# A change to a kernel

A Trainium2 kernel in raw Bass. Each change is traced through the code before it is run; then its result is given, and at the end why.

## The inputs

From the reference program:

~~~python
D_MODEL = 1024
BATCH = 1
SEQ = 256
DEPTH = 1
DEC_BATCH = 1
DEC_SEQ = 1024
PAST_LEN = 128
D_MIX = D_MODEL
POOL_WIDTH = D_MIX // 2
POOL_WINDOWS = (2, 4, 8, 16)
POOL_GROUP = POOL_WIDTH // len(POOL_WINDOWS)
MLSTM_WIDTH = D_MIX - POOL_WIDTH
MLSTM_HEADS = 4
MLSTM_HEAD_DIM = MLSTM_WIDTH // MLSTM_HEADS
CHUNK = 128
N_GATE_COLS = 4 * MLSTM_HEADS
OFF_POOL = 0
OFF_Q = OFF_POOL + POOL_WIDTH
OFF_K = OFF_Q + MLSTM_WIDTH
OFF_V = OFF_K + MLSTM_WIDTH
OFF_O = OFF_V + MLSTM_WIDTH
OFF_G = OFF_O + MLSTM_WIDTH
P_IN = OFF_G + N_GATE_COLS
N_GROUPS = 4
EXPERTS_PER_GROUP = 8
N_EXPERTS = N_GROUPS * EXPERTS_PER_GROUP
TOP_K_INNER = 2
D_EXPERT = D_MODEL // 2
MOE_BLOCK = 128
EPS = 1e-6
kernel_name = "hymba_pool_mlstm_hmoe_encoder"
_drawn_inputs = setup_inputs
def setup_inputs(seed: int = 0) -> dict:
    key = jax.random.key(seed)
    ks = jax.random.split(key, 20)
    f32 = jnp.float32
    nrm = lambda k, shape, s: jax.random.normal(k, shape, f32) * s
    H = MLSTM_HEADS
    i_bias = nrm(ks[6], (DEPTH, 2 * H), 0.1)
    f_bias = jnp.tile(jnp.linspace(3.0, 6.0, H, dtype=f32), 2)[None, :] + nrm(ks[7], (DEPTH, 2 * H), 0.1)
    return {
        "x_prompt": nrm(ks[0], (BATCH, SEQ, D_MODEL), 1.0),
        "x_sample": nrm(ks[1], (DEC_BATCH, DEC_SEQ, D_MODEL), 1.0),
        "norm1_g": 1.0 + nrm(ks[2], (DEPTH, D_MODEL), 0.05),
        "w_in": nrm(ks[3], (DEPTH, D_MODEL, P_IN), D_MODEL ** -0.5),
        "pool_w": nrm(ks[4], (DEPTH, len(POOL_WINDOWS), POOL_GROUP, POOL_GROUP), POOL_GROUP ** -0.5),
        "pool_scale": 1.0 + nrm(ks[5], (DEPTH, POOL_WIDTH), 0.1),
        "gate_b": jnp.concatenate([i_bias, f_bias], axis=-1),
        "head_norm_g": 1.0 + nrm(ks[8], (DEPTH, MLSTM_WIDTH), 0.05),
        "w_out": nrm(ks[9], (DEPTH, D_MIX, D_MODEL), D_MIX ** -0.5),
        "norm2_g": 1.0 + nrm(ks[10], (DEPTH, D_MODEL), 0.05),
        "router_group_w": nrm(ks[11], (DEPTH, D_MODEL, N_GROUPS), D_MODEL ** -0.5),
        "router_group_b": nrm(ks[12], (DEPTH, N_GROUPS), 0.01),
        "router_expert_w": nrm(ks[13], (DEPTH, D_MODEL, N_GROUPS, EXPERTS_PER_GROUP), D_MODEL ** -0.5),
        "router_expert_b": nrm(ks[14], (DEPTH, N_GROUPS, EXPERTS_PER_GROUP), 0.01),
        "expert_w_gate": nrm(ks[15], (DEPTH, N_EXPERTS, D_MODEL, D_EXPERT), D_MODEL ** -0.5),
        "expert_w_up": nrm(ks[16], (DEPTH, N_EXPERTS, D_MODEL, D_EXPERT), D_MODEL ** -0.5),
        "expert_w_down": nrm(ks[17], (DEPTH, N_EXPERTS, D_EXPERT, D_MODEL), D_EXPERT ** -0.5),
        "final_norm_g": 1.0 + nrm(ks[18], (D_MODEL,), 0.05),
    }
def setup_inputs(seed=0):
    import zlib
    import numpy as np
    out = dict(_drawn_inputs(seed))
    spreads = {}
    factors = {'router_group_b': 3.399, 'router_expert_b': 3.554}
    for name, (base, spread) in spreads.items():
        noise = np.random.default_rng([zlib.crc32(name.encode()), seed]).standard_normal(out[name].shape)
        drawn = base * np.exp(spread * noise) if base else spread * noise
        out[name] = __import__('jax').numpy.asarray(drawn.astype(out[name].dtype))
    for name, factor in factors.items():
        out[name] = (out[name] * factor).astype(out[name].dtype)
    return out
~~~

## The kernel

This version passes the check below. Parts that the changes do not touch are left out, as marked.

~~~python
from contextlib import ExitStack
import numpy as np
import concourse.bass as bass
from concourse import mybir
F32 = mybir.dt.float32
F32R = mybir.dt.float32r
BF16 = mybir.dt.bfloat16
I32 = mybir.dt.int32
ALU = mybir.AluOpType
ACT = mybir.ActivationFunctionType
AX = mybir.AxisListType
P = 128
# ... lines 13 to 15 left out
def build(nc, x_prompt, x_sample, norm1_g, w_in, pool_w, pool_scale, gate_b, head_norm_g, w_out,
# ... lines 17 to 21 left out
    NT = T // P
    C0 = S0 // P
    KD = D // P
    NG = pool_w.shape[1]
    WINDOWS = (2, 4, 8, 16)
    H = head_norm_g.shape[1] // P
    PW, MW = NG * P, H * P
# ... lines 29 to 35 left out
    SEGS = [(0, 512), (512, 512), (1024, 256)]
    assert (NT, KD, NG, H, KF, E) == (10, 8, 4, 4, 4, 32) and D == 1024
# ... lines 38 to 40 left out
    pooled_dram = nc.dram_tensor("pooledT", (PW, T), F32).ap()
    ogate_dram = nc.dram_tensor("ogateT", (MW, T), F32).ap()
# ... lines 43 to 59 left out
    edge = const("edge", [P, NG, 16])
    wpool = const("wpool", [P, NG, P])
    pscale = const("pscale", [P, NG])
    hgain = const("hgain", [P, H])
# ... lines 64 to 75 left out
    hstat = const("hstat", [P, 2, NT, H])
# ... lines 77 to 98 left out
    qT = at("qT", Q0, [P, H, T], F32)
    kT = at("kT", Q0 + 20 * KB, [P, H, T], F32)
    v = at("v", Q0 + 40 * KB, [P, NT, H, P + 1], F32)
    PADW = 8 + S0 + 8 + S1 + 8
    pos = [8, 16 + S0]
    u_ext = at("u_ext", Q0, [P, NG, PADW], F32)
    ps_a = at("ps_a", Q0 + 4 * NG * PADW, [P, PADW], F32)
    ps_b = at("ps_b", Q0 + 4 * (NG + 1) * PADW, [P, PADW], F32)
    A0 = Q0 + 4 * (NG + 2) * PADW
# ... lines 108 to 113 left out
    V0 = Q0 + 40 * KB + 4 * NT * H * (P + 1)
# ... lines 115 to 117 left out
    h_fb = at("h_fb", X0, [P, 2, NT, MW], F32)
    wo_hi = at("wo_hi", X0 + 40 * KB, [P, KD, D], F32R)
    state = at("state", X0 + 72 * KB, [P, 2, H, P + 1], F32)
# ... lines 121 to 138 left out
    og = at("og", X0 + 76 * KB, [P, 2, H, P], F32)
# ... lines 140 to 167 left out
    psum = nc.alloc_psum_tensor("psum", [P, 8, 512], F32)
# ... lines 169 to 171 left out
    with ctx:
# ... lines 173 to 179 left out
        pool_step, consts_done, bias_zero, edges_done, gate_slot_zero = (
            sem(n) for n in ("pool_step", "consts_done", "bias_zero", "edges_done", "gate_slot_zero"))
        sq_done, root_done, xn_done, xt_ready, xhi_done, xlo_done = (
            sem(n) for n in ("sq_done", "root_done", "xn_done", "xt_ready", "xhi_done", "xlo_done"))
        pads_zero, whi_done, wlo_done, proj_ready, act_took, gates_took, v_took = (
            sem(n) for n in ("pads_zero", "whi_done", "wlo_done", "proj_ready", "act_took", "gates_took", "v_took"))
# ... lines 186 to 189 left out
        kq_ready, nm_ready, uk_done, wgt_done, s_done, qi_done, kv_ready, rdn_done, state_done, h_done = (
            sem(n) for n in ("kq_ready", "nm_ready", "uk_done", "wgt_done", "s_done", "qi_done", "kv_ready", "rdn_done", "state_done", "h_done"))
        wo_load = [sem(f"wo_load{i}") for i in range(2)]
        wohi_done, wolo_done = sem("wohi_done"), sem("wolo_done")
        c_in = [sem(f"c_in{i}") for i in range(2)]
        g2_in = sem("g2_in")
        xc_in = [sem(f"xc_in{i}") for i in range(2)]
        hsum_done, hss_done, hroot_done, hrecip_done, hn_done, hT_ready, mixf_done, mixhi_done, mixlo_done = (
            sem(n) for n in ("hsum_done", "hss_done", "hroot_done", "hrecip_done", "hn_done", "hT_ready", "mixf_done",
                             "mixhi_done", "mixlo_done"))
        out_ready, x1_done, x1root_done, xn2_done, xn2T_ready, xn2T_done, logits_ready, logits_taken = (
            sem(n) for n in ("out_ready", "x1_done", "x1root_done", "xn2_done", "xn2T_ready", "xn2T_done", "logits_ready",
                             "logits_taken"))
        xn2_out = [sem(f"xn2_out{i}") for i in range(2)]
        list_out = [sem(f"list_out{i}") for i in range(2)]
        chosen_done, rank_ready, slots_done, count_ready, rounds_done, wexp_done, wts_done = (
            sem(n) for n in ("chosen_done", "rank_ready", "slots_done", "count_ready", "rounds_done", "wexp_done",
                             "wts_done"))
        e_load = [sem(f"e_load{i}") for i in range(NST)]
        row_load = [sem(f"row_load{i}") for i in range(2)]
        gx_load = [sem(f"gx_load{i}") for i in range(2)]
        ehi_done, elo_done, piece_used, row_done, rows_copied, ext_ready, exhi_done, exlo_done = (
            sem(n) for n in ("ehi_done", "elo_done", "piece_used", "row_done", "rows_copied",
                             "ext_ready", "exhi_done", "exlo_done"))
        sg_done, h_ready, ht_ready, hthi_done, htlo_done, y_left, y_right, y_out, row_step = (
            sem(n) for n in ("sg_done", "h_ready", "ht_ready", "hthi_done", "htlo_done", "y_left", "y_right", "y_out",
                             "row_step"))
        f_in = [sem(f"f_in{i}") for i in range(NT)]
        f_out, gf_in, f_sum, f_root, f_done = sem("f_out"), sem("gf_in"), sem("f_sum"), sem("f_root"), sem("f_done")
# ... lines 219 to 238 stand in the diff
            if n < 4:
                return
            m = n - 4
            if m < NPROJ and proj[m][0] == "g":
                eng.wait_ge(gates_took, proj[m][2] + 1)
            elif m < NPROJ and proj[m][0] == "o":
                eng.wait_ge(ev_full, place["o", proj[m][1] - O, proj[m][2]] + 1)
            elif m < NPROJ:
                eng.wait_ge(act_took, act_results(m + 1))
            else:
                eng.wait_ge(v_took, m - NPROJ + 1)
        ring = []
        for n, (kind, m, s) in enumerate(proj):
            if kind == "o":
                ring.append(("o", m - O, s))
            for g in mixer_after.get(n, ()):
                ring += [("a", g, s2) for s2 in range(len(SEGS))]
        place = {key: i for i, key in enumerate(ring)}
        def chunk_of(step, back):
            if not back:
                return step
            return C0 - 1 - step if step < C0 else NT - 1 - (step - C0)
        NU = 4 * NT
        def unit(n):
            step, pair, d = n // 4, n // 2 % 2, n % 2
            return step, pair, d, chunk_of(step, d)
        def complete_after(t):
            return 4 * (C0 if t < C0 else max(t, NT - 1 + C0 - t) + 1)
# ... lines 267 to 287 left out
        def _(sp):
            def slice_in(m):
                if m >= 2:
                    sp.wait_ge(wlo_done, m - 1)
                if m == G:
                    sp.wait_ge(gate_slot_zero, 1)
                    for blk in range(4):
                        c = GATES + H * blk
                        sp.dma_start(w_st[:, m % 2, :, 32 * blk:32 * blk + H],
                                     w_in[0, :, c:c + H].rearrange("(p k) n -> p k n", k=KD)).then_inc(w_load[m % 2], 16)
                    return
                first = max(x for x in COL if x <= m)
                c = COL[first] + (m - first) * P
# ... lines 301 to 304 left out
            for dst, src in (
# ... lines 306 to 312 left out
            ):
                sp.dma_start(dst, src).then_inc(consts_in, 16)
            sp.wait_ge(bias_zero, 1)
            for d in range(2):
                for kind in range(2):
                    c = kind * 2 * H + d * H
                    sp.dma_start(gbias[32 * d:32 * d + H, kind:kind + 1],
                                 gate_b[0:1, c:c + H].rearrange("a h -> h a")).then_inc(consts_in, 16)
            for m in range(2, NSL):
                slice_in(m)
            for i in range(KD):
                if i < 2:
                    sp.wait_ge(wlo_done, NSL)
# ... lines 326 to 334 left out
            for i, t in enumerate(order):
                if i >= 2:
                    sp.wait_ge(mixlo_done, i - 1)
                sp.dma_start(mixf[:, i % 2, 0:NG, :], pooled_dram[:, t * P:(t + 1) * P]
# ... lines 339 to 342 left out
            def piece_in(piece, src, d2):
# ... lines 344 to 346 left out
                sp.dma_start(dst if d2 else dst.rearrange("p a n -> p (a n)"), src).then_inc(e_load[slot], 16)
# ... lines 348 to 385 left out
        def _(pool):
# ... lines 387 to 396 left out
            pool.memset(epsc[:, :], EPS).then_inc(consts_done, 1)
            pool.memset(onec[:, :], 1.0).then_inc(consts_done, 1)
            pool.wait_ge(pool_step, 1)
            pool.affine_select(out=ident[:, :], in_=ident[:, :], compare_op=ALU.not_equal, fill=1.0, base=0,
                               pattern=[[-1, P]], channel_multiplier=1).then_inc(consts_done, 1)
            for t in range(3, NT):
                x_in_tile(t)
            pool.memset(zero_row[:, :], 0.0).then_inc(consts_done, 1)
            pool.memset(onesb[:, :], 1.0).then_inc(consts_done, 1)
# ... lines 406 to 409 left out
            pool.affine_select(out=identb[:, :], in_=identb[:, :], compare_op=ALU.not_equal, fill=1.0, base=0,
                               pattern=[[-1, P]], channel_multiplier=1).then_inc(consts_done, 1)
            for d, sign in enumerate((1, -1)):
                pool.affine_select(out=maskb[:, d, :], in_=maskb[:, d, :], compare_op=ALU.is_ge, fill=MASKED, base=0,
                                   pattern=[[sign, P]], channel_multiplier=-sign).then_inc(consts_done, 1)
            pool.affine_select(out=laterb[:, :], in_=laterb[:, :], compare_op=ALU.is_ge, fill=0.0, base=-1,
                               pattern=[[1, P]], channel_multiplier=-1).then_inc(consts_done, 1)
# ... lines 417 to 421 left out
            pool.iota(rowval[:, :, :], pattern=[[T, 2], [P, NT]], base=0, channel_multiplier=1).then_inc(consts_done, 1)
# ... lines 423 to 427 left out
            pool.tensor_copy(ramp[:, :], ramp_i[:, 0:EPG]).then_inc(consts_done, 1)
            pool.tensor_copy(ebase[:, :], ramp_i[:, EPG:EPG + E]).then_inc(consts_done, 1)
            pool.dma_start(list_dram.rearrange("(q n) a -> q (n a)", q=80), sentinel[:, :]).then_inc(list_set, 16)
            for i, (kind, c, s) in enumerate(ring):
                a, n = SEGS[s]
                dram = ogate_dram if kind == "o" else pooled_dram
# ... lines 434 to 481 left out
            n_half = load_half_steps(pool)
            with pool.Fori(1, n_half) as j:
                list_in(2 * j + 1, 1)
                rows_in(2 * j + 1, 1)
                rows_out(2 * j - 2, 0)
                list_in(2 * j + 2, 0)
                rows_in(2 * j + 2, 0)
                rows_out(2 * j - 1, 1)
            rows_out(2 * n_half - 2, 0)
            rows_out(2 * n_half - 1, 1)
        @block.tensor
        def _(pe):
            def product3(out, a, b, start, stop):
                (a_hi, a_lo), (b_hi, b_lo) = a, b
                pe.matmul(out, a_hi, b_hi, start=start, stop=False)
                pe.matmul(out, a_hi, b_lo, start=False, stop=False)
                return pe.matmul(out, a_lo, b_hi, start=False, stop=stop)
            def picks(r):
                return row_picks[:, r:r + 1].broadcast_to([P, P])
            def one_row(row):
                return ident[0:64, row:row + 1].broadcast_to([64, P])
            def x_transposes(t):
                pe.wait_ge(xn_done, t + 1)
                if t >= 2:
                    pe.wait_ge(xlo_done, t - 1)
                for k in range(KD):
                    last = pe.transpose(psum[:, 4 + 2 * (t % 2) + k // 4, (k % 4) * P:(k % 4 + 1) * P],
                                        xn[:, t % 2, k:D:KD], ident[:, :])
                last.then_inc(xt_ready, 1)
# ... lines 511 to 516 stand in the diff
                    j = 3 * g + s - 4
                    if j >= 0:
                        pe.wait_ge(ev_full, place["a", j // 3, j % 3] + 1)
                    out = psum[:, 4 + (3 * g + s) % 4, :]
                    a, n = SEGS[s]
                    parts = [(0, 0, S0), (S0, 1, a + n - S0)] if s == 0 else [(0, 1, n)]
                    for col, seq, m in parts:
                        first = pos[seq] + a + col - (S0 if seq else 0)
                        last = pe.matmul(out[:, col:col + m], wpool[:, g, :], u_ext[:, g, first:first + m],
                                         start=True, stop=True)
                    last.then_inc(mixer_ready, 1)
            pe.wait_ge(consts_in, 16 * 11)
            for n, (kind, m, s) in enumerate(proj):
                a, length = SEGS[s]
                pe.wait_ge(wlo_done, m + 1)
                pe.wait_ge(xlo_done, (a + length) // P)
                bank_free(pe, n)
                for k in range(KD):
# ... lines 535 to 542 stand in the diff
                    pe.wait_ge(ev_full, place["a", NG - 1, 2] + 1)
                    pe.wait_ge(rows_ready, 1)
                    for c in range(NT):
                        for kind, row in enumerate((g_m, g_i, g_b)):
                            o = (c % 3) * 108 + kind * 36
                            last = pe.transpose(psum[:, 4 + c // 3, o:o + 36], row[0:36, c * P:(c + 1) * P],
                                                ident[0:36, 0:36])
                    last.then_inc(turned, 1)
                    for r in range(2 * H):
                        last = pe.matmul(psum[:, 7, 256 + r * NT:256 + (r + 1) * NT], one_row(32 * (r // H) + r % H), mlast[:, :],
                                         start=True, stop=True)
                    last.then_inc(dec_ready, 1)
            for t in range(NT):
                n = NPROJ + t
                if t == 0:
                    pe.wait_ge(wlo_done, NSL)
                bank_free(pe, n)
                for k in range(KD):
                    tok = slice(t * P, (t + 1) * P)
                    last = product3(psum[:, n % 4, :], (xT_hi[:, k, tok], xT_lo[:, k, tok]),
                                    (w_hi[:, :, k, :], w_lo[:, :, k, :]), k == 0, k == KD - 1)
                last.then_inc(proj_ready, 1)
            def unit_scores(n):
                step, pair, d, ck = unit(n)
                tok = slice(ck * P, (ck + 1) * P)
                heads = (2 * pair, 2 * pair + 1)
                if n >= 2:
                    pe.wait_ge(qi_done, n - 1)
                for hh_, h in enumerate(heads):
# ... lines 572 to 576 left out
                for hh_, h in enumerate(heads):
                    out = psum[:, 4 * d + 1, hh_ * P:(hh_ + 1) * P]
                    pe.matmul(out, identb[:, :], maskb[:, d, :], start=True, stop=False)
                    pe.matmul(out, picks(d * H + h), negm[:, tok], start=False, stop=True)
                for hh_, h in enumerate(heads):
                    last = pe.matmul(psum[:, 4 * d + 1, (2 + hh_) * P:(3 + hh_) * P],
                                     picks(d * H + h), e_inter[:, tok], start=True, stop=True)
# ... lines 584 to 609 left out
            def h_transposes(i):
# ... lines 611 to 613 left out
                for k in range(H):
# ... lines 615 to 653 left out
            pe.wait_ge(consts_done, N_CONST)
# ... lines 655 to 723 left out
            last_i = 2 * n_half - 1
            down(lambda c: last_piece(last_i, c), last_i)
        @block.scalar
        def _(act):
            steps = [0]
            def link(ins):
                steps[0] += 1
                ins.then_inc(act_step, 1)
                act.wait_ge(act_step, steps[0])
            def w_part(m):
                act.wait_ge(w_load[m % 2], 16 * (m // 2 + 1 + (3 if m >= G and m % 2 == G % 2 else 0)))
                if m >= 4:
                    act.wait_ge(proj_ready, last_use[m - 4])
                act.activation(w_hi[:, m % 4, :, :], w_st[:, m % 2, :, :], ACT.Copy).then_inc(whi_done, 1)
            def x_part(t):
                act.wait_ge(xt_ready, t + 1)
                b = 4 + 2 * (t % 2)
                for half in range(2):
                    ins = act.activation(xT_hi[:, 4 * half:4 * half + 4, t * P:(t + 1) * P],
                                         psum[:, b + half, :].rearrange("p (k n) -> p k n", k=4), ACT.Copy)
                ins.then_inc(xhi_done, 1)
            def ring_slot(i):
                if i >= 4:
                    act.wait_ge(ev_out[i % 4], 16 * (i // 4))
            def take(n):
                kind, m, s = proj[n]
                a, length = SEGS[s]
                src = psum[:, n % 4, 0:length]
# ... lines 752 to 761 stand in the diff
                    ring_slot(i)
                    act.activation(ev[:, i % 4, 0:length], src, ACT.Sigmoid).then_inc(ev_full, 1)
                elif kind == "k":
                    if m == K and s == 0:
                        act.wait_ge(dec_ready, 1)
                        act.activation(g_e[:, :], g_e[:, :], ACT.Exp).then_inc(e_inter_exp, 1)
                        act.wait_ge(e_inter_exp, 1)
                        act.activation(e_inter[0:64, :], g_e[:, :], ACT.Copy).then_inc(e_inter_hi, 1)
                        act.wait_ge(e_inter_done, 1)
# ... lines 771 to 779 stand in the diff
                    act.activation(g_e[:, :], g_e[:, :], ACT.Ln, bias=onec[0:64, :], scale=1.0).then_inc(g_ln, 1)
                for g in mixer_after.get(n, ()):
                    for s2 in range(len(SEGS)):
                        i = place["a", g, s2]
                        ring_slot(i)
                        act.wait_ge(mixer_ready, 3 * g + s2 + 1)
                        act.activation(ev[:, i % 4, 0:SEGS[s2][1]], psum[:, 4 + (3 * g + s2) % 4, 0:SEGS[s2][1]],
                                       ACT.Copy, scale=pscale[:, g:g + 1]).then_inc(ev_full, 1)
            act.wait_ge(consts_done, 2)
            for t in range(NT):
                act.wait_ge(x_load[t % 3], 16 * (t // 3 + 1))
                act.activation(junk[:, :], x_in[:, t % 3, :], ACT.Square,
                               accum_out=stat[:, 0, t:t + 1]).then_inc(sq_done, 1)
# ... lines 793 to 805 stand in the diff
            act.wait_ge(turned, 1)
            act.wait_ge(dec_ready, 1)
            for b in range(4):
                cs = min(3, NT - 3 * b)
                for kind in range(3):
                    for d in range(2):
                        src = psum[:, 4 + b, 0:cs * 108].rearrange("p (c r) -> p c r", c=cs)
                        o = kind * 36 + 32 * d
                        act.activation(cols[:, 3 * b:3 * b + cs, kind, d * H:(d + 1) * H], src[:, :, o:o + H],
                                       ACT.Exp if kind else ACT.Copy)
            act.activation(decay[:, :, :], psum[:, 7, 256:256 + 2 * H * NT].rearrange("p (r c) -> p r c", r=2 * H),
                           ACT.Exp).then_inc(cols_done, 1)
            for t in range(NT):
                act.wait_ge(proj_ready, NPROJ + t + 1)
                src = psum[:, (NPROJ + t) % 4, :].rearrange("p (h n) -> p h n", h=H)
                if t == 0:
                    act.wait_ge(v_ones, 1)
                act.activation(v[:, t, 0:H - 1, 0:P], src[:, 1:H, :], ACT.Copy)
                act.activation(v[:, t, H - 1, 0:P], src[:, 0, :], ACT.Copy).then_inc(v_took, 1)
            for i in range(4):
                act.wait_ge(ev_out[i], 16 * len(ring[i::4]))
            act.wait_ge(cols_done, 1)
            def head_squares(i):
                t = order[i]
                act.wait_ge(hsum_done, i + 1)
                for h in range(H):
                    ins = act.activation(h_fb[:, 1, t, h * P:(h + 1) * P], h_fb[:, 0, t, h * P:(h + 1) * P],
                                         ACT.Square, accum_out=hstat[:, 0, i, h:h + 1])
                ins.then_inc(hss_done, 1)
            squared = 0
            for n in range(NU):
# ... lines 837 to 843 left out
                for hh_ in range(2):
                    r = d * H + 2 * pair + hh_
                    ins = act.activation(uk[:, d, hh_, :], psum[:, 4 * d, hh_ * P:(hh_ + 1) * P], ACT.Copy,
# ... lines 847 to 851 left out
                for hh_ in range(2):
                    r = d * H + 2 * pair + hh_
# ... lines 854 to 856 left out
                if n % 4 == 3 and step < KD:
                    i = step
                    act.wait_ge(wo_load[i % 2], 16 * (i // 2 + 1))
                    act.activation(wo_hi[:, i, :], w_st[:, i % 2, :, :].rearrange("p k n -> p (k n)"),
                                   ACT.Copy).then_inc(wohi_done, 1)
            def head_roots(first, stop):
                act.wait_ge(hss_done, stop)
                act.activation(hstat[:, 1, first:stop, :], hstat[:, 0, first:stop, :], ACT.Sqrt, bias=epsc[:, :],
                               scale=1.0 / P).then_inc(hroot_done, 1)
            def norm_heads(i):
# ... lines 867 to 869 left out
                for h in range(H):
                    ins = act.activation(h_fb[:, 0, t, h * P:(h + 1) * P], h_fb[:, 0, t, h * P:(h + 1) * P], ACT.Copy,
                                         scale=hstat[:, 1, i, h:h + 1])
                ins.then_inc(hn_done, 1)
            def mix_hi_part(i):
# ... lines 875 to 877 left out
                act.activation(mix_hi[:, i % 2, :, :], mixf[:, i % 2, :, :], ACT.Copy).then_inc(mixhi_done, 1)
# ... lines 879 to 885 left out
            def xn2T_part(i):
# ... lines 887 to 889 left out
                for half in range(2):
                    ins = act.activation(xn2T[:, 4 * half:4 * half + 4, :],
                                         psum[:, 5 + half, :].rearrange("p (k n) -> p k n", k=4), ACT.Copy)
# ... lines 893 to 915 left out
            def hi_part(piece):
# ... lines 917 to 919 left out
                act.activation(e_hi[:, r, :, :], e_st[:, slot, :, :], ACT.Copy).then_inc(ehi_done, 1)
            def ex_hi_part(i, b):
                act.wait_ge(ext_ready, i + 1)
                for half in range(2):
                    ins = act.activation(ex_hi[:, b, 4 * half:4 * half + 4, :],
                                         psum[:, 2 + half, :].rearrange("p (k n) -> p k n", k=4), ACT.Copy)
                ins.then_inc(exhi_done, 1)
            def ht_hi_part(i):
                act.wait_ge(ht_ready, i + 1)
                act.activation(ht_hi[:, :, :], psum[:, 6, :].rearrange("p (k n) -> p k n", k=KF),
                               ACT.Copy).then_inc(hthi_done, 1)
            def y_half(i, b, whole):
                act.wait_ge(piece_used, whole)
                act.activation(yo[:, b, 0:512], psum[:, 4, :], ACT.Copy).then_inc(y_left, 1)
# ... lines 934 to 979 left out
        def _(dve):
# ... lines 981 to 985 left out
            def w_part(m):
                dve.wait_ge(whi_done, m + 1)
                dve.tensor_tensor(w_lo[:, m % 4, :, :], w_st[:, m % 2, :, :], w_hi[:, m % 4, :, :].bitcast(F32),
                                  ALU.subtract).then_inc(wlo_done, 1)
                if m == G - 2:
                    dve.wait_ge(wlo_done, m + 1)
                    dve.memset(w_st[:, G % 2, :, :], 0.0).then_inc(gate_slot_zero, 1)
            def x_part(t):
                dve.wait_ge(xhi_done, t + 1)
                b = 4 + 2 * (t % 2)
                for half in range(2):
                    k = slice(4 * half, 4 * half + 4)
                    ins = dve.tensor_tensor(xT_lo[:, k, t * P:(t + 1) * P],
                                            psum[:, b + half, :].rearrange("p (k n) -> p k n", k=4),
                                            xT_hi[:, k, t * P:(t + 1) * P].bitcast(F32), ALU.subtract)
                ins.then_inc(xlo_done, 1)
            for first, width in ((0, 8), (pos[0] + S0, 8), (pos[1] + S1, 8)):
                ins = dve.memset(u_ext[:, :, first:first + width], 0.0)
            ins.then_inc(pads_zero, 1)
            dve.wait_ge(g1_in, 16)
            for t in range(NT):
                dve.wait_ge(root_done, t + 1)
                link(dve.reciprocal(stat[:, 1, t:t + 1], stat[:, 1, t:t + 1]))
                if t >= 2:
                    dve.wait_ge(xt_ready, t - 1)
                dve.scalar_tensor_tensor(out=xn[:, t % 2, :], in0=x_in[:, t % 3, :], scalar=stat[:, 1, t:t + 1],
                                         in1=g1_b[:, :], op0=ALU.mult, op1=ALU.mult).then_inc(xn_done, 1)
                if t >= 1:
                    x_part(t - 1)
                if 2 <= t < 6:
                    w_part(t - 2)
# ... lines 1017 to 1023 stand in the diff
                lo, hi, cur = 1, PADW, 0
                while 2 * r < w:
                    lo, hi = lo + r, hi - r
                    link(dve.tensor_tensor(bufs[1 - cur][:, lo:hi], bufs[cur][:, lo - r:hi - r],
                                           bufs[cur][:, lo + r:hi + r], ALU.add))
                    cur, r = 1 - cur, 2 * r
                sums = bufs[cur]
                for seq, length in enumerate((S0, S1)):
                    for c, e in ((pos[seq], 0), (pos[seq] + length - 8, 8)):
                        ins = dve.tensor_tensor(sums[:, c:c + 8], sums[:, c:c + 8], edge[:, g, e:e + 8], ALU.mult)
                link(ins)
                for seq, length in enumerate((S0, S1)):
                    a = pos[seq]
                    ins = dve.scalar_tensor_tensor(out=u_ext[:, g, a:a + length], in0=sums[:, a:a + length],
                                                   scalar=1.0 / w, in1=u_ext[:, g, a:a + length],
                                                   op0=ALU.mult, op1=ALU.subtract)
                ins.then_inc(pooled, 1)
            def by_direction(fn):
                fn(slice(0, 32), slice(0, T), slice(0, T))
                ins = None
                for a, b in ((0, S0), (S0, T)):
                    rev = slice(b - 1, a - 1 if a else None, -1)
                    ins = fn(slice(32, 64), slice(a, b), rev)
                return ins
            def turn(dst, src):
                return by_direction(lambda r, o, i: dve.tensor_copy(dst[r, o], src[r, i]))
            def ends(x):
                return x[:, :].rearrange("p (c n) -> p c n", n=P)[:, :, P - 1]
            def starts(x):
                return x[:, :].rearrange("p (c n) -> p c n", n=P)[:, :, 0]
            def per_chunk(x):
                return x[:, :].unsqueeze(2).broadcast_to([64, NT, P])
            def chunked(x):
                return x[:, :].rearrange("p (c n) -> p c n", n=P)
            def gates_in(s, n):
                a, length = SEGS[s]
                dve.wait_ge(proj_ready, n + 1)
                if s == 0:
                    dve.wait_ge(consts_in, 16 * 11)
                dve.tensor_scalar(g_i[:, a:a + length], psum[0:64, n % 4, 0:length], gbias[:, 0:1], None, ALU.add)
                dve.tensor_scalar(g_f[:, a:a + length], psum[64:P, n % 4, 0:length], gbias[:, 1:2], None,
                                  ALU.add).then_inc(gates_took, 1)
            def gate_rows():
                dve.wait_ge(g_ln, 1)
                link(dve.scalar_tensor_tensor(out=g_f[:, :], in0=g_f[:, :], scalar=0.0, in1=g_e[:, :],
                                              op0=ALU.min, op1=ALU.subtract))
                turn(g_b, g_f)
                link(turn(g_e, g_i))
                for c in range(NT):
# ... lines 1073 to 1078 stand in the diff
                b_end, move = ends(g_f), starts(g_b)
                dve.tensor_copy(move[:, 1:C0], b_end[:, 0:C0 - 1])
                link(dve.tensor_copy(move[:, C0 + 1:NT], b_end[:, C0:NT - 1]))
                for a, b in ((0, S0), (S0, T)):
                    ins = dve.tensor_tensor_scan(g_m[:, a:b], g_b[:, a:b], g_e[:, a:b], 0.0, ALU.add, ALU.max)
                link(ins)
                m_end = ends(g_m)
                for a, b in ((0, C0), (C0, NT)):
                    dve.tensor_tensor(mprev[:, a + 1:b], m_end[:, a:b - 1], b_end[:, a:b - 1], ALU.add)
                link(dve.tensor_copy(mlast[:, :], m_end))
                dve.wait_ge(consts_done, 3)
                dve.wait_ge(list_set, 16)
                link(by_direction(lambda r, o, i: dve.tensor_scalar(negm[r, o], g_m[r, i], -1.0, None, ALU.mult)))
                by_direction(lambda r, o, i: dve.scalar_tensor_tensor(
                    out=negm[64 + r.start:64 + r.stop, o], in0=g_m[r, i], scalar=-1.0, in1=negm[r, o].bitcast(F32),
                    op0=ALU.mult, op1=ALU.subtract))
                for d in range(2):
                    dve.tensor_tensor(row_picks[:, d * H:(d + 1) * H], ident[:, 32 * d:32 * d + H],
                                      ident[:, 64 + 32 * d:64 + 32 * d + H], ALU.add)
                dve.tensor_tensor(chunked(g_i), per_chunk(mprev), chunked(g_m), ALU.subtract)
                link(dve.scalar_tensor_tensor(out=g_b[:, :], in0=g_f[:, :], scalar=-1.0, in1=g_m[:, :],
                                              op0=ALU.mult, op1=ALU.subtract))
                link(dve.tensor_tensor(chunked(g_f), chunked(g_e), per_chunk(mlast), ALU.subtract))
                link(turn(g_m, g_e))
                link(turn(g_e, g_i))
                link(turn(g_i, g_b))
                turn(g_b, g_f)
# ... lines 1106 to 1126 stand in the diff
            dve.memset(v[:, :, :, P:P + 1], 1.0).then_inc(v_ones, 1)
            dve.wait_ge(proj_ready, NPROJ + NT)
            dve.memset(state[:, :, :, :], 0.0).then_inc(state_zero, 1)
            def pair_of(x):
                return x[:, 0:2 * (P + 1)].rearrange("p (h n) -> p h n", h=2)
            def weighted(n):
                step, pair, d, ck = unit(n)
                tok = slice(ck * P, (ck + 1) * P)
                dve.wait_ge(wgt_done, n + 1)
                if n >= 2:
                    dve.wait_ge(kv_ready, n - 1)
                dve.tensor_tensor(sT[:, d, :, :], psum[:, 4 * d, 2 * P:4 * P].rearrange("p (h n) -> p h n", h=2),
                                  wgt[:, d, :, :], ALU.mult).then_inc(s_done, 1)
                dve.tensor_tensor(qi[:, d, :, :], qT[:, 2 * pair:2 * pair + 2, tok],
                                  psum[:, 4 * d + 1, 2 * P:4 * P].rearrange("p (h n) -> p h n", h=2),
                                  ALU.mult).then_inc(qi_done, 1)
            def heads_out(n):
                step, pair, d, ck = unit(n)
                r = d * H + 2 * pair
                dve.wait_ge(kv_ready, n + 1)
                num = pair_of(psum[:, 4 * d + 2, :])
                wait(dve, h_done, n - 1)
                link(dve.tensor_tensor(dn[:, d, :], num[:, :, P], cols[:, ck, 1, r:r + 2], ALU.max))
                link(dve.scalar_tensor_tensor(out=dn[:, d, :], in0=num[:, :, P], scalar=-1.0,
                                              in1=dn[:, d, :], op0=ALU.mult, op1=ALU.max))
                dve.reciprocal(rdn[:, d, :], dn[:, d, :]).then_inc(rdn_done, 1)
                if carries(step):
                    for hh_ in range(2):
                        ins = dve.scalar_tensor_tensor(
# ... lines 1156 to 1176 left out
            def mix(i):
# ... lines 1178 to 1180 left out
                for k in range(H):
                    ins = dve.scalar_tensor_tensor(out=mixf[:, b, NG + k, :], in0=psum[:, 4, k * P:(k + 1) * P],
# ... lines 1183 to 1250 left out
            def head_reciprocal(part, first, stop):
                dve.wait_ge(hroot_done, part)
                dve.reciprocal(hstat[:, 1, first:stop, :], hstat[:, 1, first:stop, :]).then_inc(hrecip_done, 1)
            dve.wait_ge(consts_done, N_CONST)
# ... lines 1255 to 1381 left out
def kernel(**inputs):
# ... lines 1383 to 1388 left out
    for name in _INS:
        a = _np.ascontiguousarray(inputs[name])
        arrays[f"in_{name}_dram"] = a
        args.append(nc.dram_tensor(f"in_{name}_dram", a.shape, _mybir.dt.from_np(a.dtype), kind="ExternalInput").ap())
    for i, name in enumerate(("x_prompt", "x_sample")):
        args.append(nc.dram_tensor(f"out_{i}_dram", inputs[name].shape, _mybir.dt.float32, kind="ExternalOutput").ap())
# ... lines 1395 to 1397 left out
~~~

## The check

Each version is built for the chip and then run in the instruction-level simulator with its race detector on. The run must end, and the outputs must be finite and agree with the reference within bounds. A version can fail by a data race, a semaphore race, a deadlock, NaN or inf, wrong values, a read of memory that it has not written, or a refusal by the build. The simulator fills memory that was never written with NaN and refuses most reads of bytes that still belong to an earlier tile. The race detector takes semaphore waits and drains, with what follows from them, as order. Queue order serves between TensorE's matmuls and transposes, except in the row-tile case below; on another engine it does not order a compute instruction's write after an earlier compute instruction's read, whatever the distance. It also counts as data races, when nothing orders them, two engines on one PSUM bank and 32-partition quadrant, reads included; two matmuls from different row tiles of one tiling mode into one bank and quadrant; and two Pool instructions in which different Q7 cores both read or both write the same 16 partitions, the cores being counted from each operand's start partition. A wait on an engine's compute instruction covers its earlier compute instructions. Most reads of SBUF or PSUM bytes last written under another tensor's name are refused, padding included.

## Change 1, to the kernel above

~~~diff
--- before.py
+++ after.py
@@ -219,20 +219,27 @@
         pool_past = sem("pool_past")
         dve_step, act_step = sem("dve_step"), sem("act_step")
         block = ctx.enter_context(nc.Block())
-        U, G, O, K, Q, VV = 0, NG, NG + 1, NG + 1 + H, NG + 1 + 2 * H, NG + 1 + 3 * H
+        U, G, U_LAST, O, K, Q, VV = 0, NG - 1, NG, NG + 1, NG + 1 + H, NG + 1 + 2 * H, NG + 1 + 3 * H
         NSL = VV + H
-        COL = {U: 0, Q: PW, K: PW + MW, VV: PW + 2 * MW, O: PW + 3 * MW}
+        COL = {U: 0, U_LAST: (NG - 1) * P, Q: PW, K: PW + MW, VV: PW + 2 * MW, O: PW + 3 * MW}
         GATES = PW + 4 * MW
         N_EDGE = sum(w - 1 for w in WINDOWS)
         N_CONST = 12
         proj, mixer_after = [], {}
-        for first, count, kind in ((U, NG, "u"), (G, 1, "g"), (O, H, "o"), (K, H, "k"), (Q, H, "q")):
-            for s in range(len(SEGS)):
+        NS = len(SEGS)
+        proj += [("u", U + c, 0) for c in range(NG - 1)]
+        proj += [("g", G, s) for s in range(NS)]
+        proj += [("u", U + c, s) for s in range(1, NS) for c in range(NG - 1)]
+        for first, count, kind in ((U_LAST, 1, "u"), (O, H, "o"), (K, H, "k"), (Q, H, "q")):
+            for s in range(NS):
                 proj += [(kind, first + c, s) for c in range(count)]
                 if kind == "o" and s < 2:
                     mixer_after[len(proj) - 1] = (2 * s, 2 * s + 1)
         NPROJ = len(proj)
         last_use = {m: n + 1 for n, (_, m, _) in enumerate(proj)}
+        parts_after = {}
+        for m in range(NSL - 4):
+            parts_after.setdefault(max(last_use[x] for x in range(m + 1)) - 1, []).append(m + 4)
         def act_results(n):
             return sum(kind in "ukq" for kind, _, _ in proj[:n])
         def bank_free(eng, n):
@@ -511,6 +518,7 @@
             pe.wait_ge(consts_done, 3)
             for t in range(4):
                 x_transposes(t)
+            transposed_after = {0: (4,), 1: (5, 6), 2: (7, 8), 3: (9,)}
             def mix_pooled(g):
                 pe.wait_ge(pooled, g + 1)
                 for s in range(len(SEGS)):
@@ -535,8 +543,8 @@
                     last = product3(psum[:, n % 4, 0:length], (w_hi[:, m % 4, k, :], w_lo[:, m % 4, k, :]),
                                     (xT_hi[:, k, a:a + length], xT_lo[:, k, a:a + length]), k == 0, k == KD - 1)
                 last.then_inc(proj_ready, 1)
-                if n < NT - 4:
-                    x_transposes(4 + n)
+                for t in transposed_after.get(n, ()):
+                    x_transposes(t)
                 for g in mixer_after.get(n, ()):
                     mix_pooled(g)
                 if kind == "o" and n + 1 < NPROJ and proj[n + 1][0] == "k":
@@ -752,10 +760,11 @@
                 if kind != "g":
                     act.wait_ge(proj_ready, n + 1)
                 if kind == "u":
+                    g = min(m, NG - 1)
                     act.wait_ge(pads_zero, 1)
                     parts = [(0, pos[0], S0), (S0, pos[1], length - S0)] if s == 0 else [(0, pos[1] + a - S0, length)]
                     for col, first, w in parts:
-                        ins = act.activation(u_ext[:, m, first:first + w], src[:, col:col + w], ACT.Copy)
+                        ins = act.activation(u_ext[:, g, first:first + w], src[:, col:col + w], ACT.Copy)
                     ins.then_inc(act_took, 1)
                 elif kind == "o":
                     i = place["o", m - O, s]
@@ -771,9 +780,9 @@
                     act.activation(kT[:, m - K, a:a + length], src, ACT.Copy, scale=float(P) ** -0.5).then_inc(act_took, 1)
                 elif kind == "q":
                     act.activation(qT[:, m - Q, a:a + length], src, ACT.Copy).then_inc(act_took, 1)
-                if s == len(SEGS) - 1 and m + 4 < NSL:
-                    w_part(m + 4)
-                if kind == "o" and m == O + 1 and s == 0:
+                for m2 in parts_after.get(n, ()):
+                    w_part(m2)
+                if proj[n - 2][0] == "g" and kind == "u" and proj[n - 1][0] == "u":
                     act.wait_ge(g_abs, 1)
                     act.activation(g_e[:, :], g_e[:, :], ACT.Exp).then_inc(g_exp, 1)
                     act.wait_ge(g_exp, 1)
@@ -793,13 +802,12 @@
                 act.wait_ge(sq_done, t + 1)
                 act.activation(stat[:, 1, t:t + 1], stat[:, 0, t:t + 1], ACT.Sqrt, bias=epsc[:, :],
                                scale=1.0 / D).then_inc(root_done, 1)
-                if t == NT - 1:
-                    take(0)
+                if t >= NT - 2:
+                    take(t - NT + 2)
                 if t >= 1:
                     x_part(t - 1)
                 if 2 <= t < 6:
                     w_part(t - 2)
-            take(1)
             x_part(NT - 1)
             for n in range(2, NPROJ):
                 take(n)
@@ -1017,7 +1025,7 @@
             x_part(NT - 1)
             def pool_group(g):
                 w = WINDOWS[g]
-                dve.wait_ge(act_took, 2 * NG + g + 1)
+                dve.wait_ge(act_took, act_results(last_use[g if g < NG - 1 else U_LAST]))
                 wait(dve, pooled, g)
                 src, bufs, r = u_ext[:, g, :], (ps_a, ps_b), 1
                 link(dve.tensor_tensor(ps_a[:, 1:PADW], src[:, 0:PADW - 1], src[:, 1:PADW], ALU.add))
@@ -1073,6 +1081,7 @@
                     ins = dve.tensor_tensor_scan(g_f[:, c * P:(c + 1) * P], g_b[:, c * P:(c + 1) * P],
                                                  zero_row[:, :], 0.0, ALU.add, ALU.add)
                 link(ins)
+            def gate_rows_stabilised():
                 dve.tensor_tensor(g_e[:, :], g_e[:, :], g_f[:, :], ALU.subtract)
                 dve.memset(mprev[:, :], 0.0)
                 link(dve.memset(g_b[:, :], 0.0))
@@ -1106,21 +1115,26 @@
                 dve.tensor_tensor(mlast[:, :], mprev[:, :], mlast[:, :], ALU.subtract).then_inc(rows_ready, 1)
             for n, (kind, m, s) in enumerate(proj):
                 if kind == "g":
+                    if s == 0:
+                        dve.wait_ge(xlo_done, NT)
                     gates_in(s, n)
                 if kind == "k" and m == K and s == 0:
                     dve.wait_ge(e_inter_hi, 1)
                     dve.tensor_tensor(e_inter[64:P, :], g_e[:, :], e_inter[0:64, :].bitcast(F32),
                                       ALU.subtract).then_inc(e_inter_done, 1)
-                if s == len(SEGS) - 1 and m + 4 < NSL:
-                    w_part(m + 4)
-                if kind == "g" and s == len(SEGS) - 1:
+                for m2 in parts_after.get(n, ()):
+                    w_part(m2)
+                if kind == "g" and s == NS - 1:
                     dve.wait_ge(gates_took, 3)
                     dve.scalar_tensor_tensor(out=g_e[:, :], in0=g_f[:, :], scalar=-1.0, in1=g_f[:, :],
                                              op0=ALU.mult, op1=ALU.min).then_inc(g_abs, 1)
+                    gate_rows()
+                if n + 1 == last_use[NG - 2]:
+                    gate_rows_stabilised()
                     dve.wait_ge(edges_done, N_EDGE)
                     pool_group(0)
                     pool_group(1)
-                    gate_rows()
+                if n + 1 == last_use[U_LAST]:
                     pool_group(2)
                     pool_group(3)
             dve.wait_ge(e_inter_done, 1)
~~~

### Trace

1. The hunks, in order.
- Slice numbers: G goes from 4 to 3, U_LAST=4 is new, O=5, K=9, Q=13, VV=17 and NSL=21 stay. `COL` gains U_LAST→384.
- `proj` is reordered and `parts_after` replaces the `s == last` rule for `w_part`.
- PE: `transposed_after` moves the x transposes into PSUM banks 4-7.
- ACT `take`: `u_ext` index `g = min(m, 3)`, `parts_after`, and the `g_abs`/Exp/Ln block under a new condition.
- ACT x loop: take(0) at t=8, take(1) at t=9.
- DVE `pool_group`: new `act_took` count.
- DVE: `gate_rows` is split and `gate_rows_stabilised` is new.
- DVE main loop: new `xlo_done` wait, and new places for `gate_rows` and the pool groups.

2. New `proj`, as (kind,m,s).
- n0-2 are u0,u1,u2 at s=0, and n3-5 are g3 at s=0,1,2.
- n6-8 are u0,u1,u2 at s=1, and n9-11 are the same at s=2.
- n12-14 are u4, n15-26 are o, n27-38 are k and n39-50 are q.
- NPROJ=51, as before (12+3+36). `mixer_after` has keys 18 and 22.
- `last_use`: 0→10, 1→11, 2→12, 3→6, 4→15, o5..8→24..27, k→36..39, q→48..51.
- `parts_after`: m=0→n9:[4], m=1→n10:[5], m=2→n11:[6], m=3→max 12→n11:[6,7], m=4→n14:[8], m=5→n23:[9], and so on up to m=16→n50:[20]. The parts stay in increasing order, so the counts on `whi_done` and `wlo_done` keep their meaning.

3. Weight loads. Does `w_load` still count correctly with G=3?
- Slot 1 receives m=1 (16) and then G (four DMAs, 80). `w_part(3)` waits 16·(1+1+3)=80, and m=5 waits 16·(3+3)=96. Both agree.
- `slice_in(3)` waits `wlo_done` 2 and `gate_slot_zero`. DVE sets the latter in `w_part(1)` (m == G-2), at t=3.
- `slice_in(4)` has first=4 and c=384, the fourth pool group, which ACT writes to `u_ext[:, 3]`. The m=0..2 slices keep c=0,128,256.
- `w_hi` slot 0 is reused by m=4 only after `proj_ready` ≥ `last_use[0]`=10. This closes.

4. PE transposes against the `xlo_done` waits.
- n0-3 have s=0 and need `xlo_done` 4. After n0 comes T4, after n1 T5 and T6, after n2 T7 and T8, after n3 T9.
- n4 needs 8, with T7 already issued. n5 needs 10, with T9 issued.
- T_t needs `xn_done` t+1 and `xlo_done` t-1.
- ACT at t=8 runs root(8), then take(0), which needs `proj_ready` 1. That is available once x_part(3) has run at t=4.
- ACT at t=9 runs take(1), then x_part(8), then x_part(9).
- x_part(4) at t=5 needs T4, which follows n0. n0 needs `wlo_done` 1, given at t=2.
- x_part(5) needs T5, which follows n1 (`wlo_done` 2, t=3). x_part(7) at t=8 needs T7, which follows n2 (`wlo_done` 3, t=4).
- T9 follows n3, which needs `wlo_done` 4 (t=5), and `bank_free` returns for n<4.
- n4 needs `act_took` 1, n5 needs 2 and n6 needs 3. Takes 0, 1 and 2 supply these. No cycle arises in this phase.

5. The ACT gate block. The condition is `proj[n-2]` g, kind u, `proj[n-1]` u.
- n=0: proj[-2] is q, so false. n=1: proj[-1] is q, so false.
- n=6: proj[4] is g but proj[5] is g, so false.
- n=7: proj[5] is g and proj[6] is u, so true. The block fires once, in take(7).
- take(7) waits `proj_ready` 8. PE n7 needs `bank_free` m=3, that is `gates_took` 1. n8 needs 2 and n9 needs 3.
- DVE at n3-5 runs `gates_in` and then increments `g_abs`. `gate_rows` waits `g_ln` 1.
- Does ACT reach n7 without further DVE work? Takes 3-5 have no parts and take(6) needs n6 only. PE n6 and n7 use weights 0 and 1, which are done. So `g_ln` arrives.

6. DVE from n9 to n14. Can the pool groups block a weight part that PE needs?
- n9: `w_part(4)` waits `whi_done` 5. ACT gives it after take(9), where `w_load[0]` 48 depends on `wlo_done` 3.
- n10: part 5. Its load needs `wlo_done` 4.
- n11: parts 6 and 7. Their loads need `wlo_done` 5 and 6, given at n9 and n10. ACT's waits are `proj_ready` 12 and 6.
- `last_use[2]`=12 fires at n11, after those parts. `pool_group(0)` waits act_results(10)=10-3=7, which is the increment of take(9), u0 at s=2. Group 1 waits 8, from take(10).
- PE n12 needs `wlo_done` 5, which is given.
- n14: part 8 needs `proj_ready` 15 and `wlo_done` 7 for its load. Group 2 then waits act_results(12)=9 and group 3 waits act_results(15)=12, from take(14).
- o5..o8 at n15-18 need `wlo_done` 6..9, all issued before group 2. `mix_pooled` at n18 and n22 then finds `pooled` 1..4 reachable.

7. The split of `gate_rows`. The first part ends on `link(ins)` after the scans, so the subtract on `g_e` and `g_f` is ordered.
- `memset(g_b)` follows those linked scans, which read `g_b`.
- The weight parts placed in between touch only `w_lo`, `w_st` and `w_hi`.
- ACT's Exp on `g_e` follows `g_abs`, and DVE's read of it follows `g_ln`.
- `rows_ready` is still incremented once, and PE waits for it after n26.
- `ps_a` and `ps_b` reuse is covered by `wait(dve, pooled, g)`.

8. Aliasing. The first gate product (n3) now lands in PSUM before all x tiles are consumed.
- `gates_in(0)` follows `dve.wait_ge(xlo_done, NT)`. That covers DVE's earlier reads of `x_in`. Through `xhi_done` and `xt_ready` it also covers ACT's squares and PE's reads of `xn`.
- The allocations of the `g_*` rows, `negm` and `row_picks` are left out, so any overlap with other buffers cannot be formed.
- `gate_rows` reads `zero_row`, which Pool writes with the fourth printed `consts_done` increment. The `consts_done` 3 wait comes later, inside the second part.
- `gate_rows` used to follow `edges_done`. Was that removed wait the only order between the Pool `memset(zero_row...)` and the scan? It now runs at n5, before `dve.wait_ge(edges_done, N_EDGE)`.

9. The chain to `zero_row`.
- ACT waits `consts_done` 2 and PE waits `consts_done` 3, which cover epsc, onec and ident only.
- The Pool memset of `zero_row` comes after `x_in_tile(3..9)`. Those DMAs are issued before the memset, so `x_load` says nothing about it.
- `gates_in` waits `consts_in`, which counts SP DMAs. `g_ln`, `proj_ready` and `gate_slot_zero` carry no later Pool instruction.
- `list_set` and `edges_done` are both waited only after the scans.
- The Trainium skill, "Trainium Architecture — The Big Picture", states that engines synchronize only through semaphores. No printed wait lies between the Pool write and the DVE scan's read.
- The increments of `edges_done` are in left-out lines, as is the DVE preamble. The printed waits of 2 and 3 at start-up and the late `N_CONST` wait show no higher count before this point.

10. Weighing. Counts, weight slots, PSUM banks and waits close, with no deadlock or wrong index found. The scans in `gate_rows` now read `zero_row` ahead of the `edges_done` wait, and no printed wait orders them after Pool's memset. The detector judges order, not timing, so once both have executed this would show on any schedule. The expected first failure is a data race on `zero_row` between Pool and DVE.

Verdict before the run: it fails with a data race (chance of passing: 30 in 100).

### Result

The version failed with a data race.

~~~text
RaceCondition: Single-core race (core 0)
READ(zero_row_54) without proper synchronization with prior op WRITE(zero_row_54) which is Pool instruction #22, but this READ is only synchronized with Pool instructions through #14.
Prior Instruction I-586 :  PL Memset out=[dt.float32@zero_row_54_set:[[128, 64], [1, 128]]] mode=Const constant=0  update:S[consts_done]++1
Current Instruction I-6246 : DVE TensorScalarPtr wait:S[dve_step]>=12 out=[dt.float32@g_f_101_set:[[1280, 64], [1, 128]]] in=[dt.float32@g_b_103_set:[[1280, 64], [1, 128]], 0, dt.float32@zero_row_54_set:[[128, 64], [1, 128]]] op0=AluOpType.add reverse0=False op1=AluOpType.add reverse1=False apply_transpose=False is_tensor_scalar_addr=False is_scalar_tensor_tensor=True is_tensor_tensor_scan=True negate_second_output=False 
~~~

## Trying a fix

Steps 8 and 9 found this fault: `zero_row_54` is what Pool #22 writes and the DVE scan I-6246 reads, with Pool known only through #14. The scan needs `consts_done` 4; `gate_rows` is the only printed reader, so the wait belongs there.

~~~diff
--- before.py
+++ after.py
@@ -1074,4 +1074,5 @@
             def gate_rows():
                 dve.wait_ge(g_ln, 1)
+                dve.wait_ge(consts_done, 4)
                 link(dve.scalar_tensor_tensor(out=g_f[:, :], in0=g_f[:, :], scalar=0.0, in1=g_e[:, :],
                                               op0=ALU.min, op1=ALU.subtract))
~~~

The printed increments of `consts_done` add up to `N_CONST` = 12, and `zero_row` is the fourth, so the count reaches the right memset. Pool issues it after its x tiles, all consumed before `gates_in`, so a deadlock is unlikely. Later increments follow on Pool and do not race with the wait. The remaining risk is a buffer in left-out lines that the old `edges_done` wait also protected from the early gate rows. Chance of passing: 82 in 100.

The patched version passed the check.

The run confirms that the wait for the fourth increment gives the missing order and that no second fault hid behind the first; the patched version was not run on a chip. The patch cures the fault and keeps the whole change. It holds the steps of `gate_rows` before the scans too, which do not read `zero_row`; the line just before the scan loop would also serve. The later `dve.wait_ge(consts_done, 3)` is now redundant.

## Why change 1 failed

The rule is in the Trainium skill, "Trainium Architecture — The Big Picture": engines synchronize only through semaphores. In the passing kernel `gate_rows()` ran after `dve.wait_ge(edges_done, N_EDGE)`, whose increments are not printed; it is likely the wait that covered the memset.

On a chip the order is equally missing. The scan depends on tile 9 being loaded and projected, while the memset directly follows the issue of that load, so timing would likely hide the fault; not run.

The trace in hindsight. Steps 8 and 9 decided it, and both hold. Step 1 errs on one point that did not matter: `transposed_after` does not move the x transposes into PSUM banks 4-7. `x_transposes` is unchanged and wrote those banks before; only the products after which tiles 6 to 9 are transposed change.

Step 9 rested on left-out lines, the `edges_done` increments and the DVE preamble. The message settles that neither orders the memset before the scan. The patched version's pass with a count of 4 agrees with step 8's "fourth printed" increment. Step 8 left open any overlap of the `g_*` rows, `negm` and `row_picks` with other buffers. The pass closes that doubt for the check, along with the deadlock and count questions of steps 3 to 7.

To carry over. When a block is moved ahead of a wait it used to follow, list every buffer it reads or writes, constants included. For each, find an order that still puts the other engines' earlier writes before its reads, and their earlier reads and writes before its writes. A wait placed for another purpose, here likely `edges_done`, may have been the only order.
